# Reordering of the group scan's tail, the pooling window sums and one early modulation column in the hybrid SSD block

A Trainium2 kernel in Tile, reviewed for correctness before it was run.

## The reference

~~~python
import jax, jax.numpy as jnp
from jax import lax
import numpy as np
D_MODEL = 1024
BATCH = 1
SEQ = 512
DEPTH = 1
D_INNER = 2 * D_MODEL
SSD_HEAD_DIM = 64
SSD_HEADS = D_INNER // SSD_HEAD_DIM
SSD_GROUPS = 4
SSD_HEADS_PER_GROUP = SSD_HEADS // SSD_GROUPS
SSD_STATE = 128
CONV_WIDTH = 4
CHUNK = 128
XBC_WIDTH = D_INNER + 2 * SSD_GROUPS * SSD_STATE
DT_MIN = 0.001
DT_MAX = 0.1
POOL_WINDOWS = (2, 4, 8, 16)
POOL_GROUPS = len(POOL_WINDOWS)
POOL_WIDTH = D_MODEL
POOL_GROUP_WIDTH = POOL_WIDTH // POOL_GROUPS
N_BRANCHES = 2
D_FF = 4 * D_MODEL
N_MOD = 6
NORM_EPS = 1e-5
IN_SPLITS = (D_INNER,
             D_INNER + XBC_WIDTH,
             D_INNER + XBC_WIDTH + SSD_HEADS,
             D_INNER + XBC_WIDTH + SSD_HEADS + POOL_WIDTH)
IN_COLS = IN_SPLITS[-1] + N_BRANCHES * D_MODEL
kernel_name = "hybrid_ssd_pool_gated_block"
def rmsnorm(x, w, eps=NORM_EPS):
    x32 = x.astype(jnp.float32)
    y = x32 * lax.rsqrt(jnp.mean(x32 * x32, axis=-1, keepdims=True) + eps)
    return y.astype(x.dtype) * w
def causal_depthwise_conv(u, w, b):
    k_width = w.shape[0]
    seq = u.shape[1]
    up = jnp.pad(u, ((0, 0), (k_width - 1, 0), (0, 0)))
    out = b
    for k in range(k_width):
        out = out + up[:, k:k + seq] * w[k]
    return out
def segsum_decay(a_cs):
    q = a_cs.shape[-1]
    seg = a_cs[..., :, None] - a_cs[..., None, :]
    mask = jnp.tril(jnp.ones((q, q), dtype=bool))
    return jnp.exp(jnp.where(mask, seg, -jnp.inf))
def ssd_chunked_scan(xdt, dtA, bmat, cmat):
    b, seq, _, p = xdt.shape
    g, hg, n, q = SSD_GROUPS, SSD_HEADS_PER_GROUP, SSD_STATE, CHUNK
    nc = seq // q
    x = xdt.astype(jnp.float32).reshape(b, nc, q, g, hg, p)
    a = dtA.astype(jnp.float32).reshape(b, nc, q, g, hg).transpose(0, 3, 4, 1, 2)
    bc = bmat.astype(jnp.float32).reshape(b, nc, q, g, n)
    cc = cmat.astype(jnp.float32).reshape(b, nc, q, g, n)
    a_cs = jnp.cumsum(a, axis=-1)
    scores = jnp.einsum('bclgn,bcsgn->bgcls', cc, bc)
    mmat = scores[:, :, None] * segsum_decay(a_cs)
    y_diag = jnp.einsum('bghcls,bcsghp->bclghp', mmat, x)
    decay_states = jnp.exp(a_cs[..., -1:] - a_cs)
    states = jnp.einsum('bcsgn,bghcs,bcsghp->bcghpn', bc, decay_states, x)
    chunk_decay = jnp.exp(a_cs[..., -1])
    def step(h, inp):
        s_c, d_c = inp
        return h * d_c[..., None, None] + s_c, h
    h0 = jnp.zeros((b, g, hg, p, n), jnp.float32)
    _, prev = lax.scan(step, h0, (jnp.moveaxis(states, 1, 0), jnp.moveaxis(chunk_decay, 3, 0)))
    prev = jnp.moveaxis(prev, 0, 1)
    y_off = jnp.einsum('bclgn,bcghpn,bghcl->bclghp', cc, prev, jnp.exp(a_cs))
    return (y_diag + y_off).reshape(b, seq, SSD_HEADS, p)
def causal_multiscale_pool(u, pool_w, pool_scale):
    b, seq, _ = u.shape
    gw = POOL_GROUP_WIDTH
    u32 = u.astype(jnp.float32)
    cs = jnp.concatenate([jnp.zeros((b, 1, POOL_WIDTH), jnp.float32), jnp.cumsum(u32, axis=1)], axis=1)
    count = jnp.arange(1, seq + 1, dtype=jnp.float32)[:, None]
    outs = []
    for gi, win in enumerate(POOL_WINDOWS):
        csg = cs[:, :, gi * gw:(gi + 1) * gw]
        start = jnp.concatenate([jnp.zeros((b, win - 1, gw), jnp.float32), csg[:, :seq - win + 1]], axis=1)
        mean = (csg[:, 1:] - start) / jnp.minimum(count, float(win))
        outs.append(mean - u32[..., gi * gw:(gi + 1) * gw])
    pooled = jnp.stack(outs, axis=2).astype(u.dtype)
    y = jnp.einsum('blgc,gcd->blgd', pooled, pool_w).reshape(b, seq, POOL_WIDTH)
    return y * pool_scale
def hybrid_mixer(h, w_in, conv_w, conv_b, dt_bias, a_log, d_skip, ssd_norm_w,
                 w_branch_ssd, pool_w, pool_scale, w_branch_pool, w_out):
    b, seq, _ = h.shape
    proj = h @ w_in
    z, xbc, dt_raw, u_pool, gate_logits = jnp.split(proj, IN_SPLITS, axis=-1)
    xbc = jax.nn.silu(causal_depthwise_conv(xbc, conv_w, conv_b))
    xs, bmat, cmat = jnp.split(xbc, (D_INNER, D_INNER + SSD_GROUPS * SSD_STATE), axis=-1)
    xs = xs.reshape(b, seq, SSD_HEADS, SSD_HEAD_DIM)
    bmat = bmat.reshape(b, seq, SSD_GROUPS, SSD_STATE)
    cmat = cmat.reshape(b, seq, SSD_GROUPS, SSD_STATE)
    dt = jax.nn.softplus(dt_raw.astype(jnp.float32) + dt_bias.astype(jnp.float32))
    a_cont = -jnp.exp(a_log.astype(jnp.float32))
    x32 = xs.astype(jnp.float32)
    y = ssd_chunked_scan(x32 * dt[..., None], dt * a_cont, bmat, cmat)
    y = y + d_skip.astype(jnp.float32)[:, None] * x32
    y = y.reshape(b, seq, D_INNER).astype(h.dtype) * jax.nn.silu(z)
    y = rmsnorm(y.reshape(b, seq, SSD_GROUPS, D_INNER // SSD_GROUPS),
                ssd_norm_w.reshape(SSD_GROUPS, D_INNER // SSD_GROUPS))
    y_ssd = y.reshape(b, seq, D_INNER) @ w_branch_ssd
    y_pool = causal_multiscale_pool(u_pool, pool_w, pool_scale) @ w_branch_pool
    g_ssd, g_pool = jnp.split(jax.nn.sigmoid(gate_logits), N_BRANCHES, axis=-1)
    return (g_ssd * y_ssd + g_pool * y_pool) @ w_out
def setup_inputs(seed: int = 0) -> dict:
    key = jax.random.key(seed)
    ks = jax.random.split(key, 24)
    f32 = jnp.float32
    nrm = lambda k, shape, s: jax.random.normal(k, shape, f32) * s
    dt0 = jnp.exp(jax.random.uniform(ks[6], (DEPTH, SSD_HEADS), f32)
                  * (np.log(DT_MAX) - np.log(DT_MIN)) + np.log(DT_MIN))
    return {
        "x": nrm(ks[0], (BATCH, SEQ, D_MODEL), 1.0),
        "c": nrm(ks[1], (BATCH, D_MODEL), 1.0),
        "w_ada": nrm(ks[2], (DEPTH, D_MODEL, N_MOD * D_MODEL), D_MODEL ** -0.5),
        "b_ada": nrm(ks[3], (DEPTH, N_MOD * D_MODEL), 0.01),
        "norm_mix_w": 1.0 + nrm(ks[4], (DEPTH, D_MODEL), 0.05),
        "w_in": nrm(ks[5], (DEPTH, D_MODEL, IN_COLS), D_MODEL ** -0.5),
        "conv_w": nrm(ks[7], (DEPTH, CONV_WIDTH, XBC_WIDTH), CONV_WIDTH ** -0.5),
        "conv_b": nrm(ks[8], (DEPTH, XBC_WIDTH), 0.01),
        "dt_bias": dt0 + jnp.log(-jnp.expm1(-dt0)),
        "a_log": jnp.log(jax.random.uniform(ks[9], (DEPTH, SSD_HEADS), f32, 1.0, 16.0)),
        "d_skip": 1.0 + nrm(ks[10], (DEPTH, SSD_HEADS), 0.1),
        "ssd_norm_w": 1.0 + nrm(ks[11], (DEPTH, D_INNER), 0.05),
        "w_branch_ssd": nrm(ks[12], (DEPTH, D_INNER, D_MODEL), D_INNER ** -0.5),
        "pool_w": nrm(ks[13], (DEPTH, POOL_GROUPS, POOL_GROUP_WIDTH, POOL_GROUP_WIDTH), POOL_GROUP_WIDTH ** -0.5),
        "pool_scale": 1.0 + nrm(ks[14], (DEPTH, POOL_WIDTH), 0.1),
        "w_branch_pool": nrm(ks[15], (DEPTH, POOL_WIDTH, D_MODEL), POOL_WIDTH ** -0.5),
        "w_out": nrm(ks[16], (DEPTH, D_MODEL, D_MODEL), D_MODEL ** -0.5),
        "norm_mlp_w": 1.0 + nrm(ks[17], (DEPTH, D_MODEL), 0.05),
        "w_up": nrm(ks[18], (DEPTH, D_MODEL, D_FF), D_MODEL ** -0.5),
        "w_down": nrm(ks[19], (DEPTH, D_FF, D_MODEL), D_FF ** -0.5),
        "norm_final_w": 1.0 + nrm(ks[20], (D_MODEL,), 0.05),
    }
def reference(x, c, w_ada, b_ada, norm_mix_w, w_in, conv_w, conv_b, dt_bias, a_log, d_skip,
              ssd_norm_w, w_branch_ssd, pool_w, pool_scale, w_branch_pool, w_out,
              norm_mlp_w, w_up, w_down, norm_final_w):
    for i in range(DEPTH):
        mod = (jax.nn.silu(c) @ w_ada[i] + b_ada[i])[:, None, :]
        shift_m, scale_m, gate_m, shift_f, scale_f, gate_f = jnp.split(mod, N_MOD, axis=-1)
        h = rmsnorm(x, norm_mix_w[i]) * (1.0 + scale_m) + shift_m
        x = x + gate_m * hybrid_mixer(h, w_in[i], conv_w[i], conv_b[i], dt_bias[i], a_log[i],
                                      d_skip[i], ssd_norm_w[i], w_branch_ssd[i], pool_w[i],
                                      pool_scale[i], w_branch_pool[i], w_out[i])
        h = rmsnorm(x, norm_mlp_w[i]) * (1.0 + scale_f) + shift_f
        x = x + gate_f * (jnp.square(jax.nn.relu(h @ w_up[i])) @ w_down[i])
    return rmsnorm(x, norm_final_w)
_drawn_inputs = setup_inputs
def setup_inputs(seed=0):
    import zlib
    import numpy as np
    out = dict(_drawn_inputs(seed))
    spreads = {}
    factors = {'b_ada': 3.147, 'conv_b': 8.0, 'd_skip': 4.082, 'ssd_norm_w': 3.804, 'pool_scale': 2.762}
    for name, (base, spread) in spreads.items():
        noise = np.random.default_rng([zlib.crc32(name.encode()), seed]).standard_normal(out[name].shape)
        drawn = base * np.exp(spread * noise) if base else spread * noise
        out[name] = __import__('jax').numpy.asarray(drawn.astype(out[name].dtype))
    for name, factor in factors.items():
        out[name] = (out[name] * factor).astype(out[name].dtype)
    return out
~~~

## The kernel before

This version passed the check below.

~~~python
from contextlib import nullcontext
import concourse.bass as bass
import concourse.tile as tile
from concourse import mybir
from concourse.masks import make_identity
F32 = mybir.dt.float32
F32R = mybir.dt.float32r
AF = mybir.ActivationFunctionType
ALU = mybir.AluOpType
P = 128
T = 512
DM = 1024
DI = 2048
NH = 32
NG = 4
HG = 8
NC = 4
EPS = 1e-5
WINS = (2, 4, 8, 16)
COLS = {}
_n = 0
for _name, _w in (
    ("b_ada", 48), ("nmix", 8), ("nmlp", 8), ("nfin", 8), ("conv_b", 24), ("conv_w", 96),
    ("ssdw", 16), ("pscale", 8), ("dskip", 16), ("dtb", 1), ("alog", 1), ("corr", 64),
):
    COLS[_name] = _n
    _n += _w
NPAR = _n
NSLOT, NRAW, NHL, NPU = 50, 4, 8, 3
H = T // 2
class Slots:
    def __init__(self, make, n):
        self.make = make
        self.free = list(range(n))
        self.owner = {}
    def get(self, dt=F32):
        i = self.free.pop(0)
        t = self.make(i, dt)
        self.owner[id(t)] = i, t
        return t
    def put(self, *ts):
        for t in ts:
            self.free.append(self.owner.pop(id(t))[0])
def block_kernel(tc, xT, crow, arow, par, adaT, wstart, wz, wx, wpool_in, wgate, wpw, wbs, wbp, wout, wup, wdn, out):
    nc = tc.nc
    act, dve, pool, pe, sp = nc.scalar, nc.vector, nc.gpsimd, nc.tensor, nc.sync
    with (
        tc.tile_pool(name="sb", bufs=1) as sb,
        tc.tile_pool(name="psp", bufs=1, space=bass.MemoryType.PSUM) as psp,
        tc.tile_pool(name="dr", bufs=1, space=bass.MemoryType.DRAM) as dr,
    ):
        count = [0]
        def slots(name, n, shape=(P, T), where=sb):
            def make(i, dt):
                count[0] += 1
                return where.tile(list(shape), dt, tag=f"{name}{i}", name=f"{name}{i}_{count[0]}", bufs=1)
            return Slots(make, n)
        S = slots("s", NSLOT)
        XS, SZ = slots("xs", 2, (P, 4, T)), slots("sz", 2, (P, 4, T))
        MT = slots("mt", 3, (P, HG, P))
        RAW = slots("raw", NRAW, (P, 1024))
        HL = slots("hl", NHL, (P, 1024))
        SM = slots("sm", 4, (P, NC))
        SM.put(*[SM.get() for _ in range(4)])
        PU, PS = slots("ps", 8, (P, T), psp), slots("ps", 8, (P, T), psp)
        PU.free, PS.free = PU.free[:NPU], PS.free[NPU:]
        par_t = sb.tile([P, NPAR], F32, name="par_t")
        def col(name, j=0, n=1, rows=P):
            a = COLS[name] + j
            return par_t[:rows, a:a + n]
        cbc = sb.tile([P, DM], F32, name="cbc")
        ident = sb.tile([P, P], F32, name="ident")
        ones = sb.tile([P, P], F32, name="ones")
        eps_t = sb.tile([P, 1], F32, name="eps_t")
        mod = sb.tile([P, 48], F32, name="mod")
        amod = sb.tile([P, 16], F32, name="amod")
        tri = sb.tile([P, P], F32, name="tri")
        zeros = sb.tile([P, NC], F32, name="zeros")
        ea = sb.tile([P, NH], F32, name="ea")
        dtk = sb.tile([P, NC, NH], F32, name="dtk")
        ncs = sb.tile([P, NC, NH], F32, name="ncs")
        cd = [sb.tile([P, NC, HG], F32, name=f"cd{i}") for i in range(2)]
        dec = [sb.tile([P, NC, HG], F32, name=f"dec{i}") for i in range(2)]
        cs_d = dr.tile([NH, T], F32, name="cs_d")
        ecs_d = dr.tile([NH, T], F32, name="ecs_d")
        def split(src):
            hi, lo = S.get(F32R), S.get(F32R)
            act.copy(hi, src)
            dve.tensor_tensor(lo, src, hi.bitcast(F32), ALU.subtract)
            return hi, lo
        def free(pairs):
            for hi, lo in pairs:
                S.put(hi, lo)
        urgent = [False]
        def load_unit(src, n=1024, low=None, at=None, cols=1024):
            at = at or HL
            with tc.high_priority() if urgent[0] else nullcontext():
                r = RAW.get()
                sp.dma_start(r[:, :n], src)
                blocks, kept = [], []
                for a in range(0, n, cols):
                    w = min(cols, n - a)
                    hi, lo = at.get(F32R), at.get(F32R)
                    act.copy(hi[:, :w], r[:, a:a + w])
                    (low or dve).tensor_tensor(lo[:, :w], r[:, a:a + w], hi[:, :w].bitcast(F32), ALU.subtract)
                    blocks += [(hi[:, o:o + P], lo[:, o:o + P]) for o in range(0, w, P)]
                    kept += [hi, lo]
            RAW.put(r)
            at.put(*kept)
            return blocks
        def mm3(ps, w, x, start, stop, t0=0, t1=T):
            (whi, wlo), (xhi, xlo) = w, x
            pe.matmul(ps, whi, xhi[:, t0:t1], start=start, stop=False)
            pe.matmul(ps, whi, xlo[:, t0:t1], start=False, stop=False)
            pe.matmul(ps, wlo, xhi[:, t0:t1], start=False, stop=stop)
        def unit(src, xs):
            w = load_unit(src)
            ps = PU.get()
            for k in range(8):
                mm3(ps, w[k], xs[k], k == 0, k == 7)
            return ps
        def ada(j, at=RAW):
            r = at.get()
            sp.dma_start(r, adaT[j])
            dve.tensor_tensor_reduce(r, r, cbc, 1.0, col("b_ada", j), ALU.mult, ALU.add, mod[:, j:j + 1])
            at.put(r)
        def column_sums(ps, sqs, c0, c1, opened=False):
            if len(sqs) == 1 and not opened:
                for c in range(c0, c1):
                    pe.matmul(ps[:, c:c + 1], sqs[0][:, c * P:(c + 1) * P], ones[:, :1], start=True, stop=True)
                return
            if not opened:
                pe.matmul(ps[:, c0:c1], ones, zeros[:, c0:c1], start=True, stop=False)
            for i, sq in enumerate(sqs):
                for c in range(c0, c1):
                    pe.matmul(ps[:, c:c + 1], sq[:, c * P:(c + 1) * P], ones[:, :1], start=False,
                              stop=i == len(sqs) - 1 and c == c1 - 1)
        def rstd(sums, n, c0, c1):
            r = SM.get()
            act.activation(r[:, c0:c1], sums[:, c0:c1], AF.Sqrt, bias=eps_t, scale=1.0 / n)
            dve.reciprocal(r[:, c0:c1], r[:, c0:c1])
            bc = PU.get()
            for c in range(c0, c1):
                pe.matmul(bc[:, c * P:(c + 1) * P], r[:, c:c + 1].broadcast_to([P, P]), ident, start=True, stop=True)
            SM.put(r)
            return bc
        def modulate(x, R, scale, shift, hi, lo, t0=0, t1=T):
            t = S.get()
            dve.scalar_tensor_tensor(t[:, t0:t1], x[:, t0:t1], scale, R[:, t0:t1], ALU.mult, ALU.mult)
            act.activation(hi[:, t0:t1], t[:, t0:t1], AF.Identity, bias=shift)
            dve.scalar_tensor_tensor(
                lo[:, t0:t1], t[:, t0:t1], shift, hi[:, t0:t1].bitcast(F32), ALU.add, ALU.subtract)
            S.put(t)
        dve.memset(ones, 1.0)
        dve.memset(zeros, 0.0)
        dve.memset(eps_t, EPS)
        make_identity(nc, ident)
        pool.affine_select(
            tri, ones, pattern=[[1, P]], compare_op=ALU.is_ge, fill=0.0, base=0, channel_multiplier=-1)
        def warm(n):
            ps = PU.get()
            for _ in range(n):
                pe.matmul(ps[:, :P], ones, ones, start=True, stop=True)
            PU.put(ps)
        early = [p_.get() for p_ in (XS, XS, SZ, SZ)]
        EARLY = Slots(lambda i, dt: early[i // 2][:, 2 * (i % 2):2 * (i % 2) + 2, :].rearrange("p a b -> p (a b)"), 8)
        with tc.manual_schedule():
            raw0 = RAW.get()
            crow_t = raw0[:1]
            sp.dma_start(crow_t, crow)
            xs0 = [S.get() for _ in range(8)]
            for k in range(8):
                sp.dma_start(xs0[k], xT[k])
            sp.dma_start(par_t, par)
            warm(6)
            act.activation(crow_t, crow_t, AF.Silu)
            cps = [PU.get(), PU.get()]
            for i in range(2):
                pe.matmul(cps[i], ones[:1, :], crow_t[:, i * T:(i + 1) * T], start=True, stop=True)
            sq = [S.get() for _ in range(8)]
            for k in range(8):
                act.activation(sq[k], xs0[k], AF.Square)
                if k in (1, 7):
                    act.copy(cbc[:, k // 4 * T:k // 4 * T + T], cps[k // 4])
                if k:
                    dve.tensor_tensor(sq[0], sq[0], sq[k], ALU.add)
            PU.put(*cps)
            RAW.put(raw0)
            warm(4)
            ps = PU.get()
            column_sums(ps, [sq[0]], 0, NC)
            S.put(*sq)
            def scale(k):
                act.activation(amod[:, k:k + 1], mod[:, 8 + k:9 + k], AF.Identity,
                               bias=col("nmix", k), scale=col("nmix", k))
            def begin(k):
                r, hi, lo = RAW.get(), HL.get(F32R), HL.get(F32R)
                sp.dma_start(r[:, :896], wstart[k])
                act.copy(hi[:, :896], r[:, :896])
                return r, hi, lo
            def end(r, hi, lo):
                dve.tensor_tensor(lo[:, :896], r[:, :896], hi[:, :896].bitcast(F32), ALU.subtract)
                pool.tensor_copy(hi[:, NH:2 * NH], lo[:, :NH].bitcast(F32))
                RAW.put(r)
                HL.put(hi, lo)
                return [(hi[:, o:o + P], lo[:, o:o + P]) for o in range(0, 896, P)]
            h = []
            ada(8, EARLY)
            R = rstd(ps, DM, 0, NC)
            PU.put(ps)
            ada(0, EARLY)
            scale(0)
            warm(3)
            first = [PS.get() for _ in range(8 - NPU)] + [PU.get() for _ in range(NPU - 1)]
            for k in range(8):
                hi, lo = S.get(F32R), S.get(F32R)
                h.append((hi, lo))
                t = S.get()
                shift = mod[:, k:k + 1]
                w = begin(k)
                if k:
                    ada(8 + k, EARLY)
                    scale(k)
                    ada(k, EARLY)
                dve.scalar_tensor_tensor(t, xs0[k], amod[:, k:k + 1], R, ALU.mult, ALU.mult)
                act.activation(hi, t, AF.Identity, bias=shift)
                w = end(*w)
                dve.scalar_tensor_tensor(lo, t, shift, hi.bitcast(F32), ALU.add, ALU.subtract)
                S.put(t)
                def dt_unit():
                    for i in range(2):
                        pe.matmul(first[0], w[0][0], h[k][i], start=k == 0 and i == 0, stop=k == 7 and i == 1)
                for i in range(3):
                    if k == 7 and i == 2:
                        dt_unit()
                    for u in range(1, 7):
                        pe.matmul(first[u], w[u][i // 2], h[k][i % 2], start=k == 0 and i == 0, stop=k == 7 and i == 2)
                if k < 7:
                    dt_unit()
            sp.dma_start(ea, arow[0:1, :].broadcast_to([P, NH]))
            act.activation(ea, ea, AF.Exp)
        PU.put(R)
        S.put(*xs0)
        XS.put(*early[:2])
        SZ.put(*early[2:])
        with tc.high_priority():
            r_ = slice(0, NH)
            w_ = NC * NH
            v, cs_t, ecs_t = S.get(), S.get(), S.get()
            tmp = [S.get() for _ in range(4)]
            e, s, s2, q = (t[:, :w_] for t in tmp)
            act.activation(v[:2 * NH], first[0][:2 * NH], AF.Identity, bias=col("dtb", rows=2 * NH))
            tk = PU.get()
            for c in range(NC):
                pe.transpose(tk[:, 2 * c * NH:2 * (c + 1) * NH], v[:2 * NH, c * P:(c + 1) * P], ident[:2 * NH, :2 * NH])
            dtf, ncf = dtk.rearrange("p c h -> p (c h)"), ncs.rearrange("p c h -> p (c h)")
            both = tk[:, :2 * w_].rearrange("p (c a h) -> p c a h", c=NC, a=2)
            dve.tensor_copy(dtk, both[:, :, 0, :])
            dve.tensor_tensor(dtk, dtk, both[:, :, 1, :], ALU.add)
            dve.scalar_tensor_tensor(e, dtf, -1.0, dtf, ALU.mult, ALU.max)
            act.activation(e, e, AF.Exp, scale=-1.0)
            dve.tensor_scalar(s, e, 2.0, None, ALU.add)
            dve.reciprocal(s, s)
            dve.tensor_tensor(s, s, e, ALU.mult)
            dve.tensor_tensor(s2, s, s, ALU.mult)
            dve.tensor_scalar(q, s2, 1.0 / 15, None, ALU.mult)
            for d in (13, 11, 9, 7, 5, 3):
                dve.scalar_tensor_tensor(q, q, 1.0 / d, s2, ALU.add, ALU.mult)
            dve.scalar_tensor_tensor(q, q, 1.0, s, ALU.add, ALU.mult)
            dve.tensor_scalar(dtf, dtf, 0.0, None, ALU.max)
            dve.scalar_tensor_tensor(dtf, q, 2.0, dtf, ALU.mult, ALU.add)
            dve.tensor_tensor(
                q.rearrange("p (c h) -> p c h", c=NC), dtk, ea.unsqueeze(1).broadcast_to([P, NC, NH]), ALU.mult)
            pe.matmul(tk[:, :w_], tri, q, start=True, stop=True)
            dve.tensor_copy(ncf, tk[:, :w_])
            tk2 = first[0]
            for c in range(NC):
                pe.transpose(tk2[r_, c * P:(c + 1) * P], ncs[:, c, :], ident)
            act.activation(cs_t[r_], tk2[r_], AF.Copy, scale=-1.0)
            act.activation(ecs_t[r_], tk2[r_], AF.Exp, scale=-1.0)
            sp.dma_start(cs_d, cs_t[r_])
            sp.dma_start(ecs_d, ecs_t[r_])
        PU.put(tk)
        S.put(v, cs_t, ecs_t, *tmp)
        took = [None]
        for u in range(1, 7):
            t = S.get()
            took.append(t)
        for u in (6, 5, 1, 2, 3, 4):
            act.copy(took[u], first[u])
        PU.put(*first[8 - NPU:])
        PS.put(*first[1:8 - NPU])
        def conv(ps, j, o=None):
            t = S.get()
            w = lambda k: col("conv_w", 4 * j + k)
            act.activation(t, ps, AF.Identity, bias=col("conv_b", j), scale=w(3))
            for sh in (1, 2, 3):
                dve.scalar_tensor_tensor(
                    t[:, sh:], ps[:, :T - sh], w(3 - sh), t[:, sh:], ALU.mult, ALU.add)
            if o is None:
                o = S.get()
            act.activation(o, t, AF.Silu)
            S.put(t)
            return o
        G = [dict() for _ in range(NG)]
        def u_x(g, i):
            def f():
                if "xs" not in G[g]:
                    G[g]["xs"] = XS.get()
                ps = unit(wx[4 * g + i], h)
                conv(ps, 4 * g + i, G[g]["xs"][:, i, :])
                PU.put(ps)
            return f
        def u_bc(g, which):
            def f():
                j = (16 if which == "b" else 20) + g
                ps = unit(wx[j], h)
                G[g][which] = conv(ps, j)
                PU.put(ps)
            return f
        def u_z(g, i):
            def f():
                if "sz" not in G[g]:
                    G[g]["sz"] = SZ.get()
                ps = unit(wz[4 * g + i], h)
                act.activation(G[g]["sz"][:, i, :], ps, AF.Silu)
                PU.put(ps)
            return f
        acc = [None] * 8
        def bs(g, jp):
            def f():
                w = load_unit(wbs[4 * g + jp])
                for jj in range(2):
                    j = 2 * jp + jj
                    ps = PU.get()
                    for k in range(4):
                        mm3(ps, w[4 * jj + k], G[g]["y"][k], k == 0, k == 3)
                    if g == 0:
                        acc[j] = S.get()
                        act.copy(acc[j], ps)
                    else:
                        dve.tensor_tensor(acc[j], acc[j], ps, ALU.add)
                    PU.put(ps)
                if jp == 3:
                    free(G[g]["y"])
            return f
        def ssd_group(g):
            bT, cT, xs, sz = G[g]["b"], G[g]["c"], G[g]["xs"], G[g]["sz"]
            heads = slice(g * HG, (g + 1) * HG)
            v3 = lambda t: t.rearrange("p (a b) -> p a b", b=64)
            v4 = lambda t: t.rearrange("p (a b) -> p a b", b=P)
            cdg, decg = cd[g % 2], dec[g % 2]
            bk = S.get()
            ps = PS.get()
            for c in range(NC):
                pe.transpose(ps[:, c * P:(c + 1) * P], bT[:, c * P:(c + 1) * P], ident)
            act.copy(bk, ps)
            PS.put(ps)
            sc = PS.get()
            for c in range(NC):
                cc = slice(c * P, (c + 1) * P)
                pe.matmul(sc[:, cc], bT[:, cc], cT[:, cc], start=True, stop=True)
            ssum = S.get()
            prev = None
            def prepare(c):
                cc = slice(c * P, (c + 1) * P)
                m = MT.get()
                sp.dma_start(m, cs_d[heads, cc].partition_broadcast(P))
                if c < 3:
                    act.activation(cdg[:, c, :], m[:, :, P - 1], AF.Exp)
                    dve.tensor_tensor(decg[:, c, :], m[:, :, P - 1], ncs[:, c, heads], ALU.add)
                    act.activation(decg[:, c, :], decg[:, c, :], AF.Exp)
                pool.affine_select(
                    m, m, pattern=[[0, HG], [1, P]], compare_op=ALU.is_ge, fill=-1e30, base=0,
                    channel_multiplier=-1)
                for i in range(HG):
                    act.activation(m[:, i, :], m[:, i, :], AF.Exp, bias=ncs[:, c, g * HG + i:g * HG + i + 1])
                dve.tensor_tensor(m, m, sc[:, cc].unsqueeze(1).broadcast_to([P, HG, P]), ALU.mult)
                ps = PS.get()
                for i in range(4):
                    pe.transpose(ps[:, i * P:(i + 1) * P], xs[:, i, cc], ident)
                xdt = S.get()
                dve.tensor_tensor(
                    v3(xdt), v3(ps), dtk[:, c, heads].unsqueeze(2).broadcast_to([P, HG, 64]), ALU.mult)
                PS.put(ps)
                xd = None
                if c < 3:
                    xd = S.get()
                    dve.tensor_tensor(
                        v3(xd), v3(xdt), decg[:, c, :].unsqueeze(2).broadcast_to([P, HG, 64]), ALU.mult)
                return m, xdt, xd
            ready = [prepare(0)]
            yield
            for c in range(NC):
                cc = slice(c * P, (c + 1) * P)
                if c < NC - 1:
                    ready.append(prepare(c + 1))
                    yield
                m, xdt, xd = ready.pop(0)
                yo = None
                if c > 0:
                    yo = PS.get()
                    for i in range(4):
                        pe.matmul(yo[:, i * P:(i + 1) * P], prev[:, i * P:(i + 1) * P], cT[:, cc],
                                  start=True, stop=True)
                if c < 3:
                    st = PS.get()
                    pe.matmul(st, bk[:, cc], xd, start=True, stop=True)
                    S.put(xd)
                    nprev = S.get()
                    if c == 0:
                        act.copy(nprev, st)
                    else:
                        dve.tensor_tensor(
                            v3(nprev), v3(prev), cdg[:, c, :].unsqueeze(2).broadcast_to([P, HG, 64]), ALU.mult)
                        dve.tensor_tensor(nprev, nprev, st, ALU.add)
                        S.put(prev)
                    PS.put(st)
                    prev = nprev
                yd = PS.get()
                for i in range(4):
                    for hh in range(2):
                        o = 64 * hh
                        pe.matmul(
                            yd[o:o + 64, i * P:(i + 1) * P],
                            xdt[:, i * P + o:i * P + o + 64], m[:, 2 * i + hh, :], start=True, stop=True)
                MT.put(m)
                S.put(xdt)
                y = S.get()
                for i in range(4):
                    dve.scalar_tensor_tensor(
                        y[:, i * P:(i + 1) * P], xs[:, i, cc], col("dskip", 4 * g + i),
                        yd[:, i * P:(i + 1) * P], ALU.mult, ALU.add)
                PS.put(yd)
                if c > 0:
                    E = S.get()
                    for hh in range(2):
                        sp.dma_start(
                            v4(E)[64 * hh:64 * hh + 64],
                            ecs_d[heads, cc].rearrange("(i t) k -> t i k", t=2)[hh].partition_broadcast(64))
                    dve.tensor_tensor(E, yo, E, ALU.mult)
                    PS.put(yo)
                    dve.tensor_tensor(y, y, E, ALU.add)
                    S.put(E)
                dve.tensor_tensor(sz[:, :, cc], v4(y), sz[:, :, cc], ALU.mult)
                act.activation(v4(y), sz[:, :, cc], AF.Square)
                pool.tensor_tensor(y[:, :2 * P], y[:, :2 * P], y[:, 2 * P:], ALU.add)
                pool.tensor_tensor(ssum[:, cc], y[:, :P], y[:, P:2 * P], ALU.add)
                S.put(y)
                yield
            S.put(prev, bk)
            PS.put(sc)
            S.put(bT, cT)
            XS.put(xs)
            yield
            ps = PS.get()
            pe.matmul(ps, ones, ssum, start=True, stop=True)
            rg = S.get()
            act.activation(rg, ps, AF.Sqrt, bias=eps_t, scale=1.0 / T)
            PS.put(ps)
            dve.reciprocal(rg, rg)
            S.put(ssum)
            yield
            ys = []
            for i in range(4):
                dve.scalar_tensor_tensor(sz[:, i, :], sz[:, i, :], col("ssdw", 4 * g + i), rg, ALU.mult, ALU.mult)
                ys.append(split(sz[:, i, :]))
            G[g]["y"] = ys
            SZ.put(sz)
            S.put(rg)
        pout = []
        held = {}
        def pool_in(gi, t):
            def f():
                win = WINS[gi]
                ps = unit(wpool_in[2 * gi + t], h)
                ups = [PADS.get() for _ in range(3)]
                up = ups[0]
                dve.memset(up[:, :16], 0.0)
                act.copy(up[:, 16:], ps)
                PU.put(ps)
                cur, w = up, 1
                flip = 1
                while w < win:
                    nxt = ups[flip]
                    flip = 3 - flip
                    lo = 2 * w - 1
                    e_ = dve if w >= 2 else pool
                    e_.tensor_tensor(nxt[:, lo:], cur[:, lo:], cur[:, lo - w:T + 16 - w], ALU.add)
                    cur, w = nxt, 2 * w
                dve.tensor_tensor(cur[:, 16:32], cur[:, 16:32], col("corr", 16 * gi, 16), ALU.mult)
                pl = S.get()
                dve.scalar_tensor_tensor(pl, cur[:, 16:], 1.0 / win, up[:, 16:], ALU.mult, ALU.subtract)
                PADS.put(*ups)
                held[gi, t] = split(pl)
                S.put(pl)
            return f
        def pool_mix(gp):
            def f():
                w = load_unit(wpw[gp])
                for gi in (2 * gp, 2 * gp + 1):
                    for d in range(2):
                        ps = PU.get()
                        for k in range(2):
                            mm3(ps, w[((gi % 2) * 2 + d) * 2 + k], held[gi, k], k == 0, k == 1)
                        t = S.get()
                        act.activation(t, ps, AF.Copy, scale=col("pscale", 2 * gi + d))
                        PU.put(ps)
                        pout.append(split(t))
                        S.put(t)
                    free([held[gi, 0], held[gi, 1]])
            return f
        G[0]["b"] = conv(took[1], 16)
        G[0]["c"] = conv(took[2], 20)
        G[0]["xs"] = XS.get()
        for i in range(4):
            conv(took[3 + i], i, G[0]["xs"][:, i, :])
        PS.put(first[0])
        S.put(*took[1:])
        for i in range(4):
            u_z(0, i)()
        def run(g, fillers):
            steps = ssd_group(g)
            n = 10
            done = 0
            for k in range(n + 1):
                if k == 9 and g == 3:
                    break
                alive = next(steps, "end")
                upto = len(fillers) * (k + 1) // (n + 1)
                for f in fillers[done:upto]:
                    f()
                done = upto
                if alive == "end":
                    break
            for f in fillers[done:]:
                f()
            return steps
        urgent[0] = True
        xbcz = lambda g: [u_bc(g, "b"), u_bc(g, "c")] + [u_x(g, i) for i in range(4)] + [u_z(g, i) for i in range(4)]
        run(0, xbcz(1))
        after = lambda g, fs: fs[:2] + [bs(g, j) for j in range(4)] + fs[2:]
        run(1, after(0, xbcz(2)))
        run(2, after(1, xbcz(3)))
        PADS = slots("pad", 9, (P, T + 16))
        pu = [pool_in(gi, t) for gi in range(4) for t in range(2)]
        rest = run(3, after(2, pu[:6] + [pool_mix(0)] + pu[6:]))
        later = [p_.get() for p_ in (XS, SZ, XS)]
        F = Slots(lambda i, dt: later[i // 4][:, i % 4, :], 12)
        merged = []
        for j in range(8):
            gp = F.get()
            ps = unit(wgate[8 + j], h)
            act.activation(gp, ps, AF.Sigmoid)
            PU.put(ps)
            merged.append(gp)
            if j == 1:
                for _ in rest:
                    pass
                later.append(SZ.get())
                F.free += range(12, 16)
                PU.free += PS.free
            if j == 3:
                for i in range(4):
                    bs(3, i)()
                pool_mix(1)()
            ada(16 + j)
        for j in range(8):
            ps = unit(wbp[j], pout)
            dve.tensor_tensor(merged[j], merged[j], ps, ALU.mult)
            PU.put(ps)
            ada(24 + j)
        free(pout)
        mg = []
        for j in range(8):
            gs = F.get()
            ps = unit(wgate[j], h)
            act.activation(gs, ps, AF.Sigmoid)
            PU.put(ps)
            dve.tensor_tensor(gs, gs, acc[j], ALU.mult)
            dve.tensor_tensor(gs, gs, merged[j], ALU.add)
            S.put(acc[j])
            F.put(merged[j])
            mg.append(split(gs))
            F.put(gs)
            ada(32 + j)
        free(h)
        for p_, t in zip((XS, SZ, XS, SZ), later):
            p_.put(t)
        xbig = [XS.get(), XS.get()]
        later = [SZ.get(), SZ.get()]
        F = Slots(lambda i, dt: later[i // 4][:, i % 4, :], 8)
        x1 = []
        for j in range(8):
            x = xbig[j // 4][:, j % 4, :]
            sp.dma_start(x, xT[j])
            x1.append(x)
        ssum = F.get()
        HALVES = ((0, H), (H, T))
        def residual(ps, j, gate, t0=0, t1=T, sums=True, apart=None):
            x = x1[j][:, t0:t1]
            dve.scalar_tensor_tensor(x, ps[:, t0:t1], mod[:, gate + j:gate + j + 1], x, ALU.mult, ALU.add)
            if not sums:
                return
            if j == 0 or apart is not None:
                act.activation((ssum if apart is None else apart)[:, t0:t1], x, AF.Square)
            else:
                s = F.get()
                act.activation(s[:, t0:t1], x, AF.Square)
                dve.tensor_tensor(ssum[:, t0:t1], ssum[:, t0:t1], s[:, t0:t1], ALU.add)
                F.put(s)
        def norm(t0, t1, sqs):
            c0, c1 = t0 // P, t1 // P
            ps = PU.get()
            column_sums(ps, sqs, c0, c1)
            bc = rstd(ps, DM, c0, c1)
            PU.put(ps)
            return bc
        for j in range(5):
            ps = unit(wout[j], mg)
            residual(ps, j, 16)
            PU.put(ps)
            ada(40 + j)
        for k in range(8):
            dve.tensor_scalar(
                amod[:, 8 + k:9 + k], mod[:, 32 + k:33 + k], 1.0, col("nmlp", k), ALU.add, ALU.mult)
        w = [load_unit(wout[j], at=S, cols=T) for j in (5, 6, 7)]
        h2 = [(S.get(F32R), S.get(F32R)) for _ in range(8)]
        for t0, t1 in HALVES:
            for j in (5, 6, 7):
                ps = PU.get()
                for k in range(8):
                    mm3(ps[:, t0:t1], w[j - 5][k], mg[k], k == 0, k == 7, t0, t1)
                residual(ps, j, 16, t0, t1)
                PU.put(ps)
            R = norm(t0, t1, [ssum])
            for k in range(8):
                modulate(x1[k], R, amod[:, 8 + k:9 + k], mod[:, 24 + k:25 + k], *h2[k], t0, t1)
            PU.put(R)
        free(mg)
        for j in range(45, 48):
            ada(j)
        def squared(u):
            dve.tensor_tensor(u, u, u, ALU.mult)
            p = split(u)
            F.put(u)
            return p
        def up(i):
            ps = unit(wup[i], h2)
            u = F.get()
            act.activation(u, ps, AF.Relu)
            PU.put(ps)
            return squared(u)
        def up_first():
            w = [load_unit(wup[i]) for i in range(3)]
            u = [F.get() for _ in range(3)]
            for t0, t1 in HALVES:
                ps = [PU.get() for _ in range(3)]
                for k in range(8):
                    for i in range(3):
                        mm3(ps[i][:, t0:t1], w[i][k], h2[k], k == 0, k == 7, t0, t1)
                for i in range(3):
                    act.activation(u[i][:, t0:t1], ps[i][:, t0:t1], AF.Relu)
                PU.put(*ps)
            return [squared(t) for t in u]
        for q in range(4):
            us = up_first() if q == 0 else []
            us += [up(8 * q + i) for i in range(len(us), 8)]
            for j in range(8 if q < 3 else 5):
                ps = unit(wdn[4 * j + q], us)
                residual(ps, j, 40, sums=q == 3)
                PU.put(ps)
                if q == 3:
                    act.activation(x1[j], x1[j], AF.Copy, scale=col("nfin", j))
            if q < 3:
                free(us)
        w = [load_unit(wdn[4 * j + 3]) for j in (5, 6, 7)]
        last_sq = F.get()
        for t0, t1 in HALVES:
            for j in (5, 6, 7):
                ps = PU.get()
                for k in range(8):
                    mm3(ps[:, t0:t1], w[j - 5][k], us[k], k == 0, k == 7, t0, t1)
                residual(ps, j, 40, t0, t1, apart=last_sq if j == 7 else None)
                act.activation(x1[j][:, t0:t1], x1[j][:, t0:t1], AF.Copy, scale=col("nfin", j))
                PU.put(ps)
            R = norm(t0, t1, [ssum, last_sq])
            for j0, j1 in ((0, 2), (2, 4), (4, 6), (6, 8)):
                x = xbig[j0 // 4][:, j0 % 4:j0 % 4 + j1 - j0, t0:t1]
                dve.tensor_tensor(x, x, R[:, t0:t1].unsqueeze(1).broadcast_to([P, j1 - j0, t1 - t0]), ALU.mult)
                sp.dma_start(out[j0:j1, :, t0:t1].rearrange("j p t -> p j t"), x)
            PU.put(R)
def kernel(**inputs):
    import numpy as np
    import concourse.bacc as bacc
    from concourse.bass_utils import run_bass_kernel_spmd as run
    f = {k: np.asarray(v) for k, v in inputs.items()}
    def cols(a):
        return a.reshape(-1, P).T
    def units(w):
        K, N = w.shape
        return np.ascontiguousarray(
            w.reshape(K // 1024, 8, P, N // P, P).transpose(3, 0, 2, 1, 4).reshape(-1, P, 1024))
    w_in = f["w_in"][0]
    o_x, o_dt, o_p, o_g = DI, DI + 3072, DI + 3072 + NH, DI + 3072 + NH + DM
    wx = w_in[:, o_x:o_dt]
    pad = np.zeros((DM, P - NH), np.float32)
    start = np.concatenate(
        [w_in[:, o_dt:o_p], pad, wx[:, 2048:2176], wx[:, 2560:2688], wx[:, 0:512]], axis=1)
    par = np.zeros((P, NPAR), np.float32)
    def put(name, a):
        par[:a.shape[0], COLS[name]:COLS[name] + a.shape[1]] = a
    put("b_ada", cols(f["b_ada"][0]))
    put("nmix", cols(f["norm_mix_w"][0]))
    put("nmlp", cols(f["norm_mlp_w"][0]))
    put("nfin", cols(f["norm_final_w"]))
    put("conv_b", cols(f["conv_b"][0]))
    put("conv_w", f["conv_w"][0].reshape(4, 24, P).transpose(2, 1, 0).reshape(P, 96))
    put("ssdw", cols(f["ssd_norm_w"][0]))
    put("pscale", cols(f["pool_scale"][0]))
    put("dskip", cols(np.repeat(f["d_skip"][0], 64)))
    put("dtb", f["dt_bias"][0].reshape(NH, 1))
    put("alog", f["a_log"][0].reshape(NH, 1))
    corr = np.concatenate([w / np.minimum(np.arange(1, 17), w) for w in WINS])
    put("corr", np.tile(corr.astype(np.float32), (P, 1)))
    pw = f["pool_w"][0].reshape(4, 2, P, 2, P)
    arrays = {
        "xT": f["x"][0].T.reshape(8, P, T),
        "crow": f["c"].reshape(1, DM),
        "arow": f["a_log"].reshape(1, NH),
        "par": par,
        "adaT": f["w_ada"][0].T.reshape(48, P, DM),
        "wstart": start.reshape(8, P, 896),
        "wz": units(w_in[:, :o_x]),
        "wx": units(wx),
        "wpool_in": units(w_in[:, o_p:o_g]),
        "wgate": units(w_in[:, o_g:]),
        "wpw": pw.transpose(0, 2, 3, 1, 4).reshape(2, 2, P, 4, P).transpose(0, 2, 1, 3, 4).reshape(2, P, 1024),
        "wbs": f["w_branch_ssd"][0].reshape(4, 4, P, 4, 2, P).transpose(0, 3, 2, 4, 1, 5).reshape(16, P, 1024),
        "wbp": units(f["w_branch_pool"][0]),
        "wout": units(f["w_out"][0]),
        "wup": units(f["w_up"][0]),
        "wdn": units(f["w_down"][0]),
    }
    arrays = {k: np.ascontiguousarray(v) for k, v in arrays.items()}
    nc = bacc.Bacc("TRN2", target_bir_lowering=False, num_devices=1, dynamic_dma_scratch_size=1024)
    args = {k: nc.dram_tensor(k, v.shape, F32, kind="ExternalInput").ap() for k, v in arrays.items()}
    out = nc.dram_tensor("out", (8, P, T), F32, kind="ExternalOutput").ap()
    with tile.TileContext(nc) as tc:
        block_kernel(tc, out=out, **args)
    r = run(nc, [arrays], core_ids=[0])
    o = r.results[0]["out"]
    return np.ascontiguousarray(o.reshape(DM, T).T).reshape(1, T, DM)
~~~

## The change

The change keeps engines busy across seams in the schedule without altering the arithmetic. Modulation column 9 is loaded before the first projection loop. The normalisation tail of each of the SSD groups 0 to 2, which produces the branch inputs `G[g]["y"]`, is spread over the first two steps of the next group instead of closing its own group. The windowed sums of each pooling unit are queued and emitted after the next unit's matmuls, so that the projection stream does not wait behind them.

~~~diff
--- before.py
+++ after.py
@@ -209,18 +209,20 @@
             R = rstd(ps, DM, 0, NC)
             PU.put(ps)
             ada(0, EARLY)
             scale(0)
+            ada(9, EARLY)
             warm(3)
             first = [PS.get() for _ in range(8 - NPU)] + [PU.get() for _ in range(NPU - 1)]
             for k in range(8):
                 hi, lo = S.get(F32R), S.get(F32R)
                 h.append((hi, lo))
                 t = S.get()
                 shift = mod[:, k:k + 1]
                 w = begin(k)
+                if k > 1:
+                    ada(8 + k, EARLY)
                 if k:
-                    ada(8 + k, EARLY)
                     scale(k)
                     ada(k, EARLY)
                 dve.scalar_tensor_tensor(t, xs0[k], amod[:, k:k + 1], R, ALU.mult, ALU.mult)
                 act.activation(hi, t, AF.Identity, bias=shift)
@@ -469,35 +471,42 @@
             SZ.put(sz)
             S.put(rg)
         pout = []
         held = {}
+        waiting = []
+        def windows():
+            while waiting:
+                waiting.pop(0)()
         def pool_in(gi, t):
             def f():
-                win = WINS[gi]
                 ps = unit(wpool_in[2 * gi + t], h)
                 ups = [PADS.get() for _ in range(3)]
-                up = ups[0]
-                dve.memset(up[:, :16], 0.0)
-                act.copy(up[:, 16:], ps)
+                dve.memset(ups[0][:, :16], 0.0)
+                act.copy(ups[0][:, 16:], ps)
                 PU.put(ps)
-                cur, w = up, 1
-                flip = 1
-                while w < win:
-                    nxt = ups[flip]
-                    flip = 3 - flip
-                    lo = 2 * w - 1
-                    e_ = dve if w >= 2 else pool
-                    e_.tensor_tensor(nxt[:, lo:], cur[:, lo:], cur[:, lo - w:T + 16 - w], ALU.add)
-                    cur, w = nxt, 2 * w
-                dve.tensor_tensor(cur[:, 16:32], cur[:, 16:32], col("corr", 16 * gi, 16), ALU.mult)
-                pl = S.get()
-                dve.scalar_tensor_tensor(pl, cur[:, 16:], 1.0 / win, up[:, 16:], ALU.mult, ALU.subtract)
-                PADS.put(*ups)
-                held[gi, t] = split(pl)
-                S.put(pl)
+                windows()
+                waiting.append(lambda: sums(gi, t, ups))
             return f
+        def sums(gi, t, ups):
+            up, win = ups[0], WINS[gi]
+            cur, w = up, 1
+            flip = 1
+            while w < win:
+                nxt = ups[flip]
+                flip = 3 - flip
+                lo = 2 * w - 1
+                e_ = dve if w >= 2 else pool
+                e_.tensor_tensor(nxt[:, lo:], cur[:, lo:], cur[:, lo - w:T + 16 - w], ALU.add)
+                cur, w = nxt, 2 * w
+            dve.tensor_tensor(cur[:, 16:32], cur[:, 16:32], col("corr", 16 * gi, 16), ALU.mult)
+            pl = S.get()
+            dve.scalar_tensor_tensor(pl, cur[:, 16:], 1.0 / win, up[:, 16:], ALU.mult, ALU.subtract)
+            PADS.put(*ups)
+            held[gi, t] = split(pl)
+            S.put(pl)
         def pool_mix(gp):
             def f():
+                windows()
                 w = load_unit(wpw[gp])
                 for gi in (2 * gp, 2 * gp + 1):
                     for d in range(2):
                         ps = PU.get()
@@ -518,34 +527,33 @@
         PS.put(first[0])
         S.put(*took[1:])
         for i in range(4):
             u_z(0, i)()
-        def run(g, fillers):
+        def run(g, fillers, before=None):
             steps = ssd_group(g)
-            n = 10
+            n = 9
             done = 0
-            for k in range(n + 1):
-                if k == 9 and g == 3:
-                    break
-                alive = next(steps, "end")
-                upto = len(fillers) * (k + 1) // (n + 1)
+            for k in range(n):
+                next(steps)
+                if k == 1 and before:
+                    for _ in before:
+                        pass
+                upto = len(fillers) * (k + 1) // n
                 for f in fillers[done:upto]:
                     f()
                 done = upto
-                if alive == "end":
-                    break
-            for f in fillers[done:]:
-                f()
+                if k == 0 and before:
+                    next(before)
             return steps
         urgent[0] = True
         xbcz = lambda g: [u_bc(g, "b"), u_bc(g, "c")] + [u_x(g, i) for i in range(4)] + [u_z(g, i) for i in range(4)]
-        run(0, xbcz(1))
+        rest = run(0, xbcz(1))
         after = lambda g, fs: fs[:2] + [bs(g, j) for j in range(4)] + fs[2:]
-        run(1, after(0, xbcz(2)))
-        run(2, after(1, xbcz(3)))
+        rest = run(1, after(0, xbcz(2)), rest)
+        rest = run(2, after(1, xbcz(3)), rest)
         PADS = slots("pad", 9, (P, T + 16))
         pu = [pool_in(gi, t) for gi in range(4) for t in range(2)]
-        rest = run(3, after(2, pu[:6] + [pool_mix(0)] + pu[6:]))
+        rest = run(3, after(2, pu[:6] + [pool_mix(0)] + pu[6:]), rest)
         later = [p_.get() for p_ in (XS, SZ, XS)]
         F = Slots(lambda i, dt: later[i // 4][:, i % 4, :], 12)
         merged = []
         for j in range(8):
~~~

## The check

The check is the build for the chip, then a run in the instruction-level simulator with its race detector on. The run must end, and the outputs must be finite and agree with the reference within bounds. The ways it can end:

A. it passes
B. a data race: two accesses to the same memory (SBUF, PSUM or DRAM) that nothing orders, a PSUM bank conflict among them
C. a semaphore race: a wait that different increments can meet, or an increment or clear that is not ordered with a wait and can change what the wait sees
D. deadlock or hang: instructions wait on each other for ever, whether the build finds the cycle, the simulator stops, or the run times out
E. NaN or inf turns up in an output or on the way
F. wrong values: finite, but they differ from the reference by more than the check allows
G. a read of memory that was never written or still holds another tile's data, or an access out of bounds
H. the build refuses the kernel: no space, an operand or instruction that the hardware rules do not allow, or a check of the builder such as low-precision accumulation
I. the chip stops the program with an error

## The review, before the run

**Generator steps.** `ssd_group` yields once after `prepare(0)`, seven times in the chunk loop (2+2+2+1), once after `XS.put(xs)` and once after `S.put(ssum)`. That is ten yields.
- `run` now calls `next(steps)` nine times, so no StopIteration can arise. It stops where the old g == 3 case stopped.
- The next run's `next(before)` at k = 0 emits the `ones`/`ssum` matmul and the reciprocal.
- `for _ in before` at k = 1 emits the splits and sets `G[g]["y"]`.
- Group 3's `rest` still finishes at j == 1.

**First use of `y`.** `bs(g, 0)` is filler index 2.
- With 14 fillers, `upto` is 1 at k = 0 and 3 at k = 1, and `before` is drained ahead of the fillers at k = 1.
- With 13 fillers, `upto` is 1, 2, 4, so index 2 runs at k = 2.
- At k = 8, `upto` equals the full length, so no filler is lost.

**XS and SZ, two slots each.**
- `xs` is still put before the ninth yield.
- `sz` of the earlier group is now held until k = 1 of the next run. The next `SZ.get()` comes from `u_z` at index 10, reached at k = 7.
- In run(3), group 2's `sz` is back before `later` asks for XS, SZ, XS. Group 3's `sz` returns at j == 1, before `later.append(SZ.get())`.

**S slots, 50.** This place deserves the least trust, because an empty list would stop the build.
- run(1): `h` 16, b and c of two groups, the scan's working tiles, eight `y` tiles and growing `acc`. The peak is about 43, just before `free(G[g]["y"])`.
- run(2): `acc` 8 is already present. The peak is about 44.
- run(3): 27 at the start (`h` 16, `acc` 8, b and c 2, old `ssum` 1). It reaches about 43 before `bs(2, 3)` frees eight, then about 46 inside `pool_mix(0)`.
- After run(3): `h` 16, `acc` 8, `pout` 8, three held pairs 6 and `ssum` 1 make 39. Draining `rest` holds `rg` and eight splits, 47 at most. `bs(3, 3)` then frees eight before the last window runs.

**PADS, nine slots.** `pool_in` takes three, then `windows()` returns the previous three. At most six are held.

**Deferred sums.** The lambda captures `gi`, `t` and `ups`, each belonging to one call, so nothing binds late. `pool_mix(0)` drains unit 5; unit 7's filler drains unit 6; `pool_mix(1)` drains unit 7. Each `held` entry therefore exists before its `mm3`. `residual` and `rstd` use `sums` only as a parameter name, so the function is not rebound. The arithmetic and the ranges read (`lo = 2 * w - 1`) are unchanged.

**PSUM.** When `before` takes a PS bank, the new group holds only `sc` among five, and the bank is put straight after the square root. `PU.free += PS.free` still follows the drain of group 3. Tile orders two engines' accesses to a bank within one tile.

**Early release in `load_unit`.** HL tiles are put before their matmuls are emitted, so four further loads in between would take those slots again ahead of the matmuls in code order. `windows()` stands after `unit` in `pool_in` and before `load_unit` in `pool_mix`, and `sums` loads no weights. The order stays safe.

**Modulation.** `ada(9, EARLY)` writes `mod[:, 9:10]` before `scale(1)` reads it. The `k > 1` guard then covers columns 10 to 15 once each. EARLY's eight views rotate as before, and Tile tracks the write after the DVE read. In the manual schedule the order stays serial, so no cycle between engines arises.

**Deadlock over slots.** Each new tile on a tag is first written after every access of its predecessor in program order. No tile is touched after its put apart from the HL pattern above.

**Numerics.** The operations and the accumulation order into `acc` are the same. Only their place in the schedule differs.

A 0.93, B 0.01, C 0.005, D 0.02, E 0.005, F 0.01, G 0.01, H 0.01, I 0.0
Forecast: A

## The result

The version passed the check. It also gave the right result on a Trainium2 chip.

## Which parts matter

Each of these was run through the same check:

- the change without its part at lines 213 to 213 (from `warm(3)`) of the kernel before: read memory that it had not written, or went out of bounds ("RuntimeError: Attempt to read data for sbuf tensor mod_72 (id: 11) accessed memory that's uninitialized")
- the change without its part at lines 221 to 222 (from `if k:`) of the kernel before: passed the check
- the change without its part at lines 473 to 500 (from `def pool_in(gi, t):`) of the kernel before: passed the check

## Why

The change moves work without altering the arithmetic, so the first things to check are that every moved producer still comes before its reader and that every hand-kept pool still has a free entry.

**Modulation column 9.** `scale(1)` reads `mod[:, 9:10]`. In the new loop the guard `if k > 1:` skips `ada(8 + k, EARLY)` at k = 1, so the only writer is the hoisted `ada(9, EARLY)`.
- The run without that line stopped with "accessed memory that's uninitialized" on `mod_72`. This shows that the hoist and the guard are two halves of one move.
- The run that kept the hoist and left the guard at `if k:` passed. There column 9 is computed twice from the same inputs, which repeats work but changes no value.

**The group tail.** `ssd_group` has ten yields: one after `prepare(0)`, seven in the chunk loop, one after `XS.put(xs)` and one after `S.put(ssum)`. `run` takes nine. For groups 0 to 2 the next run takes the tenth with `next(before)` and drains the rest with `for _ in before` at k = 1, ahead of that step's fillers. Group 3's tail is drained at j == 1 of the gate loop, before `bs(3, i)` at j == 3.
- `bs` reads `G[g]["y"]` from filler index 2. With 14 fillers `upto` is 1 and then 3, so index 2 comes up at k = 1, just after the drain. With 13 fillers it comes up at k = 2.
- Draining after the fillers at k = 1 would leave `"y"` unset when `bs(0, 0)` is called (not run).
- Taking ten steps in `run` would let the bare `next(before)` finish the generator and raise StopIteration (not run).

**Pools kept by hand.** An empty free list would raise in `self.free.pop(0)` during the build.
- SZ has two entries. The old group's `sz` comes back at k = 1, and the first `u_z` of runs 1 and 2 sits at index 10, reached at k = 7.
- XS is put before the ninth yield, as before.
- S has 50. Run 1 peaks at 43 in `bs(0, 3)`. Run 3 reaches 46 in `pool_mix(0)`. Draining the last `rest` reaches 47, from 39 plus eight splits, with `rg` taking the place of `ssum`. Four more tiles held there would have stopped the build (not run).
- PS lends one bank to the tail at k = 0, when the new group holds only `sc`. `PU.free += PS.free` comes after the last drain.

**Pooling windows.** `windows()` runs in every later `pool_in` and at the head of `pool_mix`, so `held[gi, k]` exists before `mm3` reads it. Each lambda captures `gi`, `t` and `ups` of its own call. At most six of the nine pads are taken. The run with the old pooling code beside the new `run` passed, so correctness does not rest on the deferral.

**Not settled.** No run left out the `run` rewrite or the `windows()` call in `pool_mix` alone, so the roles of both are read from code. The slot peaks are hand counts; the passing build shows only that no list ran empty. No timing is shown, so whether the moves gain speed is open.

## On a chip

This version also gave the right result on a Trainium2 chip, so the usual open question is answered for the inputs used there. The Trainium skill's page "ScalarE: Activation LUTs" says that functions such as exp and sqrt are table fits with error budgets, and sqrt's is very loose.

## The review in hindsight

The forecast of A was right. The deciding step was counting the ten yields against nine calls of `next(steps)` and placing the first `bs` after the drain at k = 1. The slot counts for S, with 47 of 50 at the last drain, closed the place it trusted least. Its line that `ada(9, EARLY)` writes the column "before `scale(1)` reads it" names the dependency that the failing run later confirmed.

One sentence is too broad: "No tile is touched after its put apart from the HL pattern above." `load_unit` also runs with `at=S` for `wout[5]` to `wout[7]`, so S tiles too are put before their matmuls are emitted. By count, the seventh and eighth `t` of `modulate` in the first half take two of those slots ahead of the second half's matmuls, so the review's sentence before it, on program order, is too broad as well. That code is outside the change, so the forecast does not suffer. The line `w = [load_unit(wout[j], at=S, cols=T) for j in (5, 6, 7)]` would have shown it.

## What to carry to other kernels

When a load is hoisted out of a loop and the loop's guard is narrowed to match, check the two as a pair: here the hoist with the old guard only repeated work, while the narrowed guard without the hoist read memory that nothing had written. When the tail of a generator is carried into a later phase, count its yields against the calls and find the first reader of what the tail produces. Then recount every hand-kept free list at the new overlap, because tiles of two phases are alive together there.
